# A change to a kernel

A Trainium2 kernel in raw Bass. Each change is traced through the code before it is run; then its result is given, and at the end why.

## The inputs

From the reference program:

~~~python
D_MODEL = 1024
BATCH = 1
SEQ = 512
DEPTH = 2
PLE_DIM = 256
A_HEADS = 8
A_HEAD_DIM = 64
IDX_HEADS = 4
IDX_DIM = 64
TOPK_MAX = 256
B_HEADS = 8
B_NOPE = 64
B_ROPE = 32
B_V = 64
Q_LORA = 384
KV_LORA = 256
C_CH = 512
CONV_W = 31
N_BRANCH = 3
BRANCH_W = 512
FF = (8 * D_MODEL + 3 * 256 - 1) // (3 * 256) * 256
ROPE_THETA = 10000.0
Q_BLOCK = 128
LN_EPS = 1e-5
RMS_EPS = 1e-6
ALPHA = (2 * DEPTH) ** 0.25
OUT_SCALE = (8 * DEPTH) ** -0.25
IN_SIZES = (A_HEADS * A_HEAD_DIM, A_HEAD_DIM, A_HEAD_DIM,
            IDX_HEADS * IDX_DIM, IDX_DIM, IDX_HEADS,
            Q_LORA, KV_LORA, B_ROPE,
            2 * C_CH,
            N_BRANCH * D_MODEL)
IN_SPLITS = tuple(int(v) for v in np.cumsum(IN_SIZES)[:-1])
N_IN = int(sum(IN_SIZES))
kernel_name = "hybrid_dsa_mla_conformer_deepnorm"
_drawn_inputs = setup_inputs
def setup_inputs(seed: int = 0) -> dict:
    key = jax.random.key(seed)
    ks = jax.random.split(key, 24)
    f32 = jnp.float32
    nrm = lambda k, shp, sc: jax.random.normal(k, shp, f32) * sc
    L, D = DEPTH, D_MODEL
    offset = jax.random.randint(ks[2], (BATCH, 1), 0, SEQ, dtype=jnp.int32)
    return {
        "x": nrm(ks[0], (BATCH, SEQ, D), 1.0),
        "p": nrm(ks[1], (DEPTH, BATCH, SEQ, PLE_DIM), 1.0),
        "positions": offset + jnp.arange(SEQ, dtype=jnp.int32)[None, :],
        "w_in": nrm(ks[3], (L, D, N_IN), D ** -0.5),
        "b_gate": nrm(ks[4], (L, N_BRANCH, D), 0.02),
        "q_norm_g": 1.0 + nrm(ks[5], (L, Q_LORA), 0.02),
        "w_uq": nrm(ks[6], (L, Q_LORA, B_HEADS * (B_NOPE + B_ROPE)), Q_LORA ** -0.5),
        "kv_norm_g": 1.0 + nrm(ks[7], (L, KV_LORA), 0.02),
        "w_ukv": nrm(ks[8], (L, KV_LORA, B_HEADS * (B_NOPE + B_V)), KV_LORA ** -0.5),
        "conv_w": nrm(ks[9], (L, CONV_W, C_CH), CONV_W ** -0.5),
        "conv_b": nrm(ks[10], (L, C_CH), 0.02),
        "conv_ln_g": 1.0 + nrm(ks[11], (L, C_CH), 0.02),
        "conv_ln_b": nrm(ks[12], (L, C_CH), 0.02),
        "w_branch": nrm(ks[13], (L, N_BRANCH, BRANCH_W, D), BRANCH_W ** -0.5 * OUT_SCALE),
        "w_out": nrm(ks[14], (L, D, D), D ** -0.5 * OUT_SCALE),
        "ln1_g": 1.0 + nrm(ks[15], (L, D), 0.02),
        "ln1_b": nrm(ks[16], (L, D), 0.02),
        "w_ffn_in": nrm(ks[17], (L, D, 2 * FF), D ** -0.5),
        "w_ffn_out": nrm(ks[18], (L, FF, D), FF ** -0.5 * OUT_SCALE),
        "w_ple_gate": nrm(ks[19], (L, D, D), D ** -0.5),
        "w_ple_proj": nrm(ks[20], (L, PLE_DIM, D), PLE_DIM ** -0.5 * OUT_SCALE),
        "ln2_g": 1.0 + nrm(ks[21], (L, D), 0.02),
        "ln2_b": nrm(ks[22], (L, D), 0.02),
    }
def setup_inputs(seed=0):
    import zlib
    import numpy as np
    out = dict(_drawn_inputs(seed))
    spreads = {}
    factors = {'b_gate': 8.0,
     'q_norm_g': 8.0,
     'w_uq': 3.286,
     'kv_norm_g': 8.0,
     'conv_b': 8.0,
     'conv_ln_g': 8.0,
     'conv_ln_b': 8.0}
    for name, (base, spread) in spreads.items():
        noise = np.random.default_rng([zlib.crc32(name.encode()), seed]).standard_normal(out[name].shape)
        drawn = base * np.exp(spread * noise) if base else spread * noise
        out[name] = __import__('jax').numpy.asarray(drawn.astype(out[name].dtype))
    for name, factor in factors.items():
        out[name] = (out[name] * factor).astype(out[name].dtype)
    return out
~~~

## The kernel

This version passes the check below. Parts that the changes do not touch are left out, as marked.

~~~python
from contextlib import ExitStack
import numpy as np
import concourse.bass as bass
from concourse import mybir
ALU = mybir.AluOpType
ACT = mybir.ActivationFunctionType
F32 = mybir.dt.float32
F32R = mybir.dt.float32r
I32 = mybir.dt.int32
P = 128
D = 1024
S = 512
L = 2
NT = S // P
DK = D // P
PLE = 256
AH, AD = 8, 64
IH, ID = 4, 64
TOPK = min(256, S // 4)
BH, BN, BR, BV = 8, 64, 32, 64
BQ = BN + BR
QL, KVL = 384, 256
CC, CW = 512, 31
CK = CC // P
FF = (8 * D + 3 * 256 - 1) // (3 * 256) * 256
FK = FF // P
# ... lines 27 to 37 left out
C_CKV = C_CQ + QL
C_KR = C_CKV + KVL
# ... lines 40 to 45 left out
TOKEN_GROUPS = [("idx", 452, 2, 4), ("cq", 416, 2, 4), ("ckv", 256, 4, 2), ("qa", 512, 2, 4)]
TOKEN_GROUPS += [("uq", 192, 3, 1)] * 4 + [("ukv", 512, 2, 1)] * 2
G_KI, G_KA, G_VA, G_WI = 256, 320, 384, 448
T_CONV = 14
T_U = T_CONV + 4
T_GATE = T_U + 6 + 4
GATES = 3 * DK
T_BR = T_GATE + GATES
T_OUT = T_BR + 12
T_PP = T_OUT + DK
# ... lines 56 to 63 stand in the diff
WS = 4
STAT = (0, 6)
FIRST = 452
EARLY = 2
START = 1
# ... lines 69 to 75 left out
UNITS = 2 * AH * NT
# ... lines 77 to 85 left out
SELECT_ROUNDS, SELECT_FRONT = TOPK // 8, 12
SELECT = [(k, part, qt) for k in range(SELECT_ROUNDS) for part in range(2) for qt in range(NT - 1, 0, -1)]
SELECT_LATE = SELECT[6 * SELECT_FRONT:]
# ... lines 89 to 99 left out
    steps = [("rope", 0), ("prep", ("B", 0))]
# ... lines 101 to 136 left out
BANKED = list(BANK_AT)
# ... lines 138 to 143 left out
def ready_at(unit):
    half = UNITS // 2
# ... lines 146 to 150 left out
for _q, _after in enumerate(([("tile", T_CONV + 2)], [("first half", T_CONV + 3)], [("tile", T_CONV + 3)])):
    FRONT += [("scratch", SCRATCH_T + IH * _q + _h) for _h in range(IH)] + _after
FRONT += [("tile", t) for t in range(T_U, T_GATE)]
CONV_PLACE = {}
# ... lines 155 to 161 stand in the diff
VS_PG = VS_LN1 + V_LN1
VS_FI = VS_PG + 2 * V_PG
VS_LN2 = VS_FI + FK // 2 * V_FI
V_LAYER = VS_LN2 + V_LN2
class Steps:
    def __init__(self, engine, semaphore):
        self.engine, self.semaphore, self.base, self.n = engine, semaphore, 0, 0
    def stage(self, base):
        self.base, self.n = base, 0
    def done(self, instruction):
        instruction.then_inc(self.semaphore, 1)
        self.n += 1
    def wait(self, back=0):
        self.engine.wait_ge(self.semaphore, self.base + (self.n - back))
    def end(self, name, n):
        assert self.n == n, f"{name} has {self.n} steps"
def build(nc, x_t, ple_t, pos, freq, weights, params, out):
    with ExitStack() as ctx:
# ... lines 180 to 182 left out
        def sem(name):
            return ctx.enter_context(nc.semaphore(name))
        xh = sb("xh", 0, [P, DK, S], F32R)
        xl = sb("xl", 16384, [P, DK, S], F32R)
        wraw = sb("wraw", 32768, [P, 2, TILE])
        wh = sb("wh", 40960, [P, WS, TILE], F32R)
        wl = sb("wl", 57344, [P, WS, TILE], F32R)
        ident = sb("ident", 73728, [P, P])
        ones_d = sb("ones_d", 74240, [P, P])
# ... lines 192 to 241 left out
        hh = sb("hh", A0 + 0, [P, FK, S], F32R)
        hl = sb("hl", A0 + 45056, [P, FK, S], F32R)
# ... lines 244 to 248 left out
        sums = [sb("sums0", A0 + 34368, [P, 2, S]), sb("sums1", A0 + 106496, [P, 2, S])]
        sq = [sb("sq0", A0 + 54848, [P, 2, S]), sb("sq1", A0 + 110592, [P, 2, S])]
        ones_1 = sb("ones_1", A0 + 127520, [P, P])
# ... lines 252 to 256 left out
        eps_ln = small[:, 24:25]
        warm = small[:, 25:26]
        mean4, var4, scale4 = small[:, 48:52], small[:, 52:56], small[:, 56:60]
# ... lines 260 to 264 left out
        psum = ctx.enter_context(nc.psum_tensor("banks", [P, 8, 512], F32))
        raw_loaded = [sem("raw_loaded0"), sem("raw_loaded1")]
        hi_ready, lo_ready, tile_used = sem("hi_ready"), sem("lo_ready"), sem("tile_used")
# ... lines 268 to 272 left out
        par_loaded, ple_loaded, out_stored = sem("par_loaded"), sem("ple_loaded"), sem("out_stored")
# ... lines 274 to 284 left out
        conv_done, stat_ready, centered_c, squared_c, sd_c, z_conv, th_ready, y2_ready = (
            sem("conv_done"), sem("stat_ready"), sem("centered_c"), sem("squared_c"), sem("sd_c"), sem("z_conv"),
            sem("th_ready"), sem("y2_ready"))
        y_high, y_low, branch_out, merged, merged_high, merged_low = (
            sem("y_high"), sem("y_low"), sem("branch_out"), sem("merged"), sem("merged_high"), sem("merged_low"))
        u_ready, shift_sum, shift_ready, shifted, squared, sum_ready, sq_summed = (
            sem("u_ready"), sem("shift_sum"), sem("shift_ready"), sem("shifted"), sem("squared"), sem("sum_ready"),
            sem("sq_summed"))
# ... lines 293 to 298 stand in the diff
            sem("p_high"), sem("p_low"), sem("pp_out"), sem("ple_th"), sem("h_done"), sem("ffn_th"), sem("ffn_s"),
            sem("ffn_high"))
        vec = sem("vec")
        passed = sem("passed")
        def width(qt):
# ... lines 304 to 309 stand in the diff
            return hconv[:, j, CW - 1:CW - 1 + S]
        def column(name, j):
            return par[:, PAR[name] + j:PAR[name] + j + 1]
        block = ctx.enter_context(nc.Block())
        @block.sync
        def _(sp):
            for t in range(2):
                sp.dma_start(wraw[:, t, :], weights[t]).then_inc(raw_loaded[t], 16)
                for j in range(2 * t, DK if t else 2):
                    sp.dma_start(u[:, j], x_t[:, j]).then_inc(x_loaded[j], 16)
            sp.wait_ge(first_low, 1)
            def load(t, tile):
                sp.wait_ge(lo_ready, tile - 1)
                sp.dma_start(wraw[:, t, :], weights[bass.ds(tile, 1)].rearrange("a p n -> (a p) n")).then_inc(
                    raw_loaded[t], 16)
# ... lines 325 to 334 stand in the diff
            nc.gpsimd.memset(causal[:], 0.0).then_inc(zeroed, 1)
            nc.gpsimd.memset(ones_d[:], 1.0 / D).then_inc(consts_ready, 1)
            nc.gpsimd.memset(ones_c[:], 1.0 / CC).then_inc(consts_ready, 1)
            nc.gpsimd.memset(ones_1[:], 1.0).then_inc(consts_ready, 1)
            nc.gpsimd.memset(eps_ln, LN_EPS).then_inc(consts_ready, 1)
# ... lines 340 to 363 left out
        for g, (name, ncol, nk, tiles) in enumerate(TOKEN_GROUPS):
# ... lines 365 to 372 left out
        def _(act):
# ... lines 374 to 388 left out
            def attention(layer, first):
                units, turns = layer * UNITS, layer * TURNS
                def arrived(kind, n, part=""):
                    act.wait_ge(turned, turns + (TURN_AT[(kind, n, part)] + 1))
# ... lines 393 to 428 left out
                for kind, n in STEPS:
# ... lines 430 to 448 left out
                    elif kind == "slot" and n in Y_SPLIT:
                        c = Y_SPLIT[n]
                        if c == 0:
# ... lines 452 to 475 stand in the diff
            act.wait_ge(raw_loaded[0], 16)
            nc.scalar.activation(wh[:, 0, 0:FIRST], wraw[:, 0, 0:FIRST], ACT.Copy).then_inc(first_high, 1)
            input_high(0)
            nc.scalar.activation(wh[:, 0, FIRST:TILE], wraw[:, 0, FIRST:TILE], ACT.Copy).then_inc(hi_ready, 1)
# ... lines 480 to 490 left out
            for layer in range(L):
                first = layer * TILES
                for kind, n in FRONT:
                    if kind == "first half":
                        continue
                    if kind == "tile":
# ... lines 497 to 503 stand in the diff
                                ple_loaded, 16)
                        if n in tile_group:
                            g, k = tile_group[n]
                            name, ncol, _, tiles = TOKEN_GROUPS[g]
                            if k == tiles - 1:
                                act.wait_ge(tile_used, first + (n + 1 + START))
# ... lines 510 to 601 left out
                for k in range(DK):
# ... lines 603 to 605 left out
                    elif k == 0:
                        act.wait_ge(h_done, layer * (DK + FK) + 2)
                    gate(T_PG + k, first, 2 + k // 2 * 2 % 6 + k % 2, th[:, k % 2, :], 0.0, ple_th)
                with act.Fori(0, FK // 2) as i:
                    for c in range(2):
                        high(T_FI + 2 * c + LEAD, first + i * 4)
                        act.wait_ge(h_done, layer * (DK + FK) + i * 2 + (DK + c + 1))
                        gate(T_FI + 2 * c, first + i * 4, 4 + 2 * c, th[:, c, :], 0.0, ffn_th)
                        high(T_FI + 2 * c + 1 + LEAD, first + i * 4)
# ... lines 615 to 638 stand in the diff
                nc.tensor.matmul(out, wh_, xh_, start=start, stop=False)
                nc.tensor.matmul(out, wh_, xl_, start=False, stop=False)
                return nc.tensor.matmul(out, wl_, xh_, start=False, stop=stop)
            def arrived(t, first):
                pe.wait_ge(lo_ready, first + (t + 1))
            def project(t, first, src_h, src_l, nk, outs, ready=None, ks=None):
# ... lines 645 to 648 left out
                lw = wl[:, t % WS, 0:nk * n].rearrange("p (k n) -> p k n", k=nk)
                for c, bank in enumerate(outs):
                    for k in ks:
                        if ready is not None and c == 0:
                            ready(k)
                        last = three(psum[:, bank, :], h[:, k, c * P:c * P + P], lw[:, k, c * P:c * P + P],
# ... lines 655 to 657 left out
            def group(t, layer, first):
                g, part = tile_group[t]
                name, ncol, nk, tiles = TOKEN_GROUPS[g]
                if part == 0:
                    if g >= 2:
                        pe.wait_ge(group_out, layer * 40 + 4 * (g - 1))
                    if g == 4:
                        pe.wait_ge(scratch_act, layer * SCRATCH + SCRATCH)
# ... lines 666 to 672 stand in the diff
                src_h, src_l, k0 = (xh, xl, 0) if g < 4 else (ch, cl, 0 if name == "uq" else 3)
                h = wh[:, t % WS, 0:nk * ncol].rearrange("p (k n) -> p k n", k=nk)
                lw = wl[:, t % WS, 0:nk * ncol].rearrange("p (k n) -> p k n", k=nk)
# ... lines 676 to 683 stand in the diff
                        th_, tl_ = src_h[:, k0 + k, b * P:b * P + P], src_l[:, k0 + k, b * P:b * P + P]
                        nc.tensor.matmul(o, th_, h[:, kk], start=(k == 0), stop=False)
# ... lines 686 to 691 stand in the diff
                if 4 <= n - 4 < SCRATCH_T:
                    pe.wait_ge(c_low, layer * 5 + (n - 7))
# ... lines 694 to 717 left out
            def attention(layer, first):
# ... lines 719 to 779 left out
                for kind, n in STEPS:
# ... lines 781 to 802 left out
                    elif kind == "value":
                        value(n)
# ... lines 805 to 838 stand in the diff
                    arrived(T_PP + q, first)
                    if q == 0:
# ... lines 841 to 844 left out
                lw = wl[:, q % WS, 0:4 * P].rearrange("p (k n) -> p k n", k=2)
                for k in range(2):
                    last = three(psum[:, 4 + 2 * (q % 2) + c, :], h[:, k, c * P:c * P + P], lw[:, k, c * P:c * P + P],
# ... lines 848 to 851 left out
            pe.sem_inc(tile_used, START)
            pe.wait_ge(consts_ready, 8)
            for _ in range(14):
                nc.tensor.matmul(psum[:, 7, 0:P], ones_c[:], ident[:], start=True, stop=True)
            pe.sem_inc(passed, 1)
            for layer in range(L):
                first = layer * TILES
# ... lines 859 to 864 stand in the diff
                        j, value = CONV_PLACE[n]
                        if n == T_CONV:
# ... lines 867 to 871 left out
                        half = {"first half": range(DK // 2), "tile": range(DK // 2 if n == T_CONV + 3 else 0, DK)}[kind]
# ... lines 873 to 881 left out
                for q in range(12):
# ... lines 883 to 899 left out
                    src_l = yl[2][:, :, CW - 1:CW - 1 + S] if br == 2 else yl[br]
# ... lines 901 to 903 left out
                def side_by_side(t, bank, src_h, src_l, ready):
                    for c in range(2):
                        arrived(t + c, first)
                    for kk in range(DK):
                        ready(kk)
                        cols = slice(kk * P, kk * P + P)
                        for c in range(2):
                            last = three(psum[:, bank + c, :], wh[:, (t + c) % WS, cols], wl[:, (t + c) % WS, cols],
                                         src_h[:, kk], src_l[:, kk], kk == 0, kk == DK - 1)
                            if kk == DK - 1:
                                last.then_inc(tile_used, 1)
# ... lines 915 to 924 stand in the diff
                norm(layer, 0, lambda: embedding(0, 0, layer, first), lambda: embedding(0, 1, layer, first))
                for q in range(1, 4):
# ... lines 927 to 933 stand in the diff
                    if k == 6:
                        pe.wait_ge(ple_th, layer * DK + (2 + 2))
                    side_by_side(T_PG + k, 2 + k % 6, xh, xl, x_block if k == 0 else lambda kk: None)
                pe.wait_ge(ple_th, layer * DK + (6 + 2))
                pe.sem_inc(passed, 1)
                with pe.Fori(0, FK // 2) as i:
                    for c in range(2):
# ... lines 941 to 954 stand in the diff
            steps = Steps(dve, vec)
            def rope(x, heads, half, c0, dst, done, count):
                x1, x2 = x[:, :, :, 0:half], x[:, :, :, half:2 * half]
                c = cos[:, :, c0:c0 + half].unsqueeze(2).to_broadcast([P, NT, heads, half])
# ... lines 959 to 1025 left out
            def attention(layer, last_conv_input):
# ... lines 1027 to 1088 left out
                for slot in range(UNITS + NORM_LAG):
# ... lines 1090 to 1105 left out
                    if slot == KEEP_SLOT:
                        steps.wait()
                        steps.done(v.tensor_scalar(keep_bias[:], work[:], -2e38, NEG, ALU.is_gt, ALU.mult))
                    if slot == KA_SLOT:
                        dve.wait_ge(ka_high, layer + 1)
                        v.tensor_tensor(ka_l[:], ka_t[:], ka_h[:].bitcast(F32), ALU.subtract).then_inc(ka_ready, 1)
                    if slot in Y_SPLIT:
                        c = Y_SPLIT[slot]
# ... lines 1114 to 1122 stand in the diff
                    v.tensor_tensor(u[:, j], u[:, j], psum[:, 2 + j % 2, :], ALU.add).then_inc(u_ready, 1)
# ... lines 1124 to 1130 stand in the diff
                steps.wait()
                for j in range(4):
                    arrive(j)
                    start(2 * j + 2)
                    start(2 * j + 3)
                    steps.wait()
# ... lines 1137 to 1141 left out
                for j in range(DK):
                    ins = v.scalar_tensor_tensor(u[:, j], psum[:, 0, :], -2.0, u[:, j], ALU.mult, ALU.add)
                    if j < 4:
                        ins.then_inc(shifted, 1)
# ... lines 1146 to 1148 left out
                steps.done(v.tensor_tensor(total, u[:, 0], u[:, 1], ALU.add))
                steps.wait()
# ... lines 1151 to 1157 stand in the diff
                    if j < DK - 1:
                        steps.done(ins)
                        steps.wait()
                    else:
# ... lines 1162 to 1188 stand in the diff
                            steps.wait(back=min(EARLY - 1, DK - 1 - j))
                        v.scalar_tensor_tensor(u[:, j], u[:, j], column(g, j), scale, ALU.mult,
# ... lines 1191 to 1198 stand in the diff
            for layer in range(L):
                first = layer * TILES
# ... lines 1201 to 1362 left out
                with dve.Fori(0, FK // 2) as i:
                    steps.stage(layer * V_LAYER + i * V_FI + VS_FI)
                    for c in range(2):
# ... lines 1366 to 1368 left out
                        steps.wait()
                        dve.wait_ge(tile_used, first + i * 4 + (T_FI + 2 * c + 2 + START))
                        v.tensor_tensor(tc, tc, psum[:, 5 + 2 * c, :], ALU.mult).then_inc(ffn_s, 1)
                        dve.wait_ge(ffn_high, layer * FK + i * 2 + (c + 1))
                        hhj, hlj = [a[:, bass.ds(i * 2 + c, 1), :].rearrange("p a n -> p (a n)") for a in (hh, hl)]
                        v.scalar_tensor_tensor(hlj, tc, 0.5, hhj.bitcast(F32), ALU.mult,
# ... lines 1375 to 1381 stand in the diff
def token_tiles(w, ncol, nk):
    k = w.shape[0] // P
    a = w.reshape(k // nk, nk, P, ncol).transpose(0, 2, 1, 3).reshape(k // nk, P, nk * ncol)
# ... lines 1385 to 1388 left out
def weight_tiles(w_in, w_uq, w_ukv, w_branch, w_out, w_ffn_in, w_ffn_out, w_ple_gate, w_ple_proj):
# ... lines 1390 to 1393 left out
    tiles = [token_tiles(idx, 452, 2), token_tiles(cq, 416, 2), token_tiles(cols(C_CKV, C_KR), 256, 4),
# ... lines 1395 to 1406 left out
    tiles.append(feature_tiles(w_out, P))
    tiles.append(padded(feature_tiles(w_ple_proj, 2 * P)))
    tiles.append(feature_tiles(w_ple_gate, P))
# ... lines 1410 to 1420 stand in the diff
           w_branch, w_out, ln1_g, ln1_b, w_ffn_in, w_ffn_out, w_ple_gate, w_ple_proj, ln2_g, ln2_b):
    import concourse.bacc as bacc
# ... lines 1423 to 1429 left out
    tiles = np.concatenate([weight_tiles(*[w[i] for w in ws]) for i in range(L)], axis=0)
# ... lines 1431 to 1448 left out
    args = [nc.dram_tensor(n, a.shape, mybir.dt.from_np(a.dtype), kind="ExternalInput").ap()
            for n, a in arrays.items()]
    args.append(nc.dram_tensor("out", _OUT, F32, kind="ExternalOutput").ap())
# ... lines 1452 to 1455 left out
~~~

## The check

Each version is built for the chip and then run in the instruction-level simulator with its race detector on. The run must end, and the outputs must be finite and agree with the reference within bounds. A version can fail by a data race, a semaphore race, a deadlock, NaN or inf, wrong values, a read of memory that it has not written, or a refusal by the build. The simulator fills memory that was never written with NaN and refuses most reads of bytes that still belong to an earlier tile.

## Change 1, to the kernel above

~~~diff
--- before.py
+++ after.py
@@ -56,8 +56,17 @@
 T_PG = T_PP + 4
 T_FI = T_PG + DK
 T_FO = T_FI + 2 * FK
-PARTS = -(-FK // DK)
-TILES = T_FO + PARTS * DK
+HALVES = 2
+HALF = S // HALVES
+WHOLE = DK - 2
+DOWN = [(j, k, None) for j in range(WHOLE) for k in range(FK)]
+DOWN += [(j, k, half) for half in range(HALVES) for j in range(WHOLE, DK) for k in range(FK)]
+DOWN_TILES = -(-len(DOWN) // DK)
+DOWN_AT = {(j, half): n for n, (j, k, half) in enumerate(DOWN) if k == FK - 1}
+SQUARES_AT = {11: (0, 1, 2, 3), 14: (4,), 17: (5,)}
+SUMS_AT, SPREAD_AT = DOWN_AT[(DK - 1, 0)] + 10, DOWN_AT[(DK - 1, 0)] + 22
+OTHER_AT = 5
+TILES = T_FO + DOWN_TILES
 assert TILES % 4 == 0
 TILE = 1024
 LEAD = 3
@@ -155,7 +164,7 @@
 for _j in range(CK):
     for _v in range(2):
         CONV_PLACE[(T_CONV if _j < 2 else T_U + 2) + 2 * _j + _v] = (_j, _v)
-V_FRONT, V_ATTN, V_CONV, V_LN1, V_LN2, V_PG, V_FI = 133 - len(SELECT_LATE), 121 + UNITS + len(SELECT_LATE), 5, 37, 21, 8, 2
+V_FRONT, V_ATTN, V_CONV, V_LN1, V_LN2, V_PG, V_FI = 133 - len(SELECT_LATE), 121 + UNITS + len(SELECT_LATE), 5, 37, 33, 8, 2
 VS_ATTN = V_FRONT
 VS_CONV = VS_ATTN + V_ATTN
 VS_LN1 = VS_CONV + V_CONV
@@ -293,6 +302,7 @@
         mean_ready, sq_ready, var_ready, warmed, sd_ready, diag_ready, spread, mean_spread = (
             sem("mean_ready"), sem("sq_ready"), sem("var_ready"), sem("warmed"), sem("sd_ready"), sem("diag_ready"),
             sem("spread"), sem("mean_spread"))
+        u_half, sq_half, sq_half_summed = sem("u_half"), sem("sq_half"), sem("sq_half_summed")
         z_ready, x_high, x_ready, z_full = (
             sem("z_ready"), sem("x_high"), sem("x_ready"), sem("z_full"))
         p_high, p_low, pp_out, ple_th, h_done, ffn_th, ffn_s, ffn_high = (
@@ -304,6 +314,12 @@
             return (qt + 1) * P
         def wide(qt):
             return sum(width(q) for q in range(1, qt))
+        def split_at(layer, n, half=0):
+            return layer * 3 * DK + DK * (n + half)
+        def stat(layer, n, half=0):
+            return layer * (1 + HALVES) + n + half
+        def columns_of(half):
+            return slice(HALF * half, HALF * half + HALF)
         def gate_at(g, j):
             return (ga, gb)[g][:, j] if g < 2 else gc[j // 4][:, j % 4]
         def conv(j):
@@ -325,10 +341,11 @@
             with sp.Fori(1, L * TILES // 2) as m:
                 for t in range(2):
                     load(t, m * 2 + t)
-            for j in range(DK):
-                sp.wait_ge(z_full, j + 1)
-                sp.dma_start(out[:, j], u[:, j]).then_inc(out_stored, 16)
-            sp.wait_ge(out_stored, 16 * DK)
+            for half in range(HALVES):
+                for j in range(DK):
+                    sp.wait_ge(z_full, DK * half + j + 1)
+                    sp.dma_start(out[:, j, columns_of(half)], u[:, j, columns_of(half)]).then_inc(out_stored, 16)
+            sp.wait_ge(out_stored, 16 * DK * HALVES)
         @block.gpsimd
         def _(pool):
             nc.gpsimd.memset(ident[:], 0.0).then_inc(zeroed, 1)
@@ -452,24 +469,35 @@
                             act.wait_ge(turn_out, turns + (TURN_AT[("prep", ("A", 3), "")] + 1))
                         nc.scalar.activation(yh[1][:, c], yb[:, c], ACT.Copy).then_inc(y_high, 1)
             def squares(layer, n, j):
-                x0 = layer * 16 + 8 * n
+                x0 = layer * (DK + WHOLE) + DK * n
                 if j < 4:
                     act.wait_ge(shifted, layer * 8 + (4 * n + j + 1))
                 else:
                     act.wait_ge(u_ready, x0 + (j + 1 + 2))
                 if j >= 3:
-                    act.wait_ge(sq_summed, layer * 14 + (7 * n + j - 2))
+                    act.wait_ge(sq_summed, layer * (DK - 1 + WHOLE - 1) + ((DK - 1) * n + j - 2))
                 dst = sums[n][:, 1] if j == 0 else sq[n][:, j % 2]
                 nc.scalar.activation(dst, u[:, j], ACT.Square).then_inc(squared, 1)
-            def deviation(layer, n):
-                act.wait_ge(warmed, layer * 2 + (n + 1 + START))
+            def squares_of_half(layer, j, half):
+                act.wait_ge(u_half, layer * 2 * HALVES + (2 * half + j - WHOLE + 1))
+                act.wait_ge(sq_summed, layer * (DK - 1 + WHOLE - 1) + (DK - 1 + j - 2))
+                nc.scalar.activation(sq[1][:, j % 2, columns_of(half)], u[:, j, columns_of(half)],
+                                     ACT.Square).then_inc(sq_half, 1)
+            def deviation(layer, n, half=None):
+                at = stat(layer, n, half or 0)
+                var = var4 if half is None else var4[:, 2 * half:2 * half + 2]
+                act.wait_ge(warmed, at + (1 + START))
                 nc.scalar.activation(warm, eps_ln, ACT.Sqrt).then_inc(warmed, 1)
-                act.wait_ge(var_ready, layer * 2 + (n + 1))
-                nc.scalar.activation(var4, var4, ACT.Sqrt, bias=eps_ln).then_inc(sd_ready, 1)
-            def norm_high(layer, n, j):
-                act.wait_ge(z_ready, layer * 16 + (8 * n + j + 1))
-                nc.scalar.activation(xh[:, j], u[:, j], ACT.Identity,
-                                     bias=column(("l1b", "l2b")[n], j)).then_inc(x_high, 1)
+                act.wait_ge(var_ready, at + 1)
+                nc.scalar.activation(var, var, ACT.Sqrt, bias=eps_ln).then_inc(sd_ready, 1)
+            def norm_high(layer, n, j, half=None):
+                act.wait_ge(z_ready, split_at(layer, n, half or 0) + (j + 1))
+                c = slice(0, S) if half is None else columns_of(half)
+                bias = column(("l1b", "l2b")[n], j)
+                if n == 1 and layer == L - 1:
+                    nc.scalar.activation(u[:, j, c], u[:, j, c], ACT.Identity, bias=bias).then_inc(z_full, 1)
+                else:
+                    nc.scalar.activation(xh[:, j, c], u[:, j, c], ACT.Identity, bias=bias).then_inc(x_high, 1)
             def input_high(j):
                 act.wait_ge(x_loaded[j], 16)
                 nc.scalar.activation(xh[:, j], u[:, j], ACT.Copy).then_inc(x_high, 1)
@@ -497,7 +525,7 @@
                         if layer == 0 or n > 0:
                             high(n + LEAD, first)
                         if n == 1:
-                            act.wait_ge(x_ready, layer * 16 + DK)
+                            act.wait_ge(x_ready, split_at(layer, 0) + DK)
                             act.dma_start(par[:], params[layer]).then_inc(
                                 par_loaded, 16)
                             act.dma_start(praw[:], ple_t[layer]).then_inc(
@@ -615,24 +643,26 @@
                         act.wait_ge(ffn_s, layer * FK + i * 2 + (c + 1 + 2))
                         nc.scalar.activation(hh[:, bass.ds(i * 2 + c, 1), :].rearrange("p a n -> p (a n)"),
                                              th[:, c, :], ACT.Copy, scale=0.5).then_inc(ffn_high, 1)
-                for k in range(PARTS * DK):
+                for k in range(DOWN_TILES):
                     if T_FO + k + LEAD < TILES or layer < L - 1:
                         high(T_FO + k + LEAD, first)
-                    j = k // PARTS
-                    if k % PARTS == 0 and j >= 4:
-                        for jj in range(4) if j == 4 else range(j - 1, j):
-                            squares(layer, 1, jj)
-                squares(layer, 1, DK - 1)
-                deviation(layer, 1)
+                    for jj in SQUARES_AT.get(k, ()):
+                        squares(layer, 1, jj)
+                    for half in range(HALVES):
+                        for j in range(WHOLE, DK):
+                            if k == -(-(DOWN_AT[(j, half)] + 1) // DK):
+                                squares_of_half(layer, j, half)
+                    if k == DOWN_TILES - 5:
+                        deviation(layer, 1, 0)
+                    if k >= DOWN_TILES - 4:
+                        for j in range(2 * (k - DOWN_TILES + 4), 2 * (k - DOWN_TILES + 4) + 2):
+                            norm_high(layer, 1, j, 0)
+                squares_of_half(layer, DK - 1, 1)
+                deviation(layer, 1, 1)
                 if layer < L - 1:
                     high(LEAD, first + TILES)
-                    for j in range(DK):
-                        norm_high(layer, 1, j)
-                else:
-                    for j in range(DK):
-                        act.wait_ge(z_ready, layer * 16 + (DK + j + 1))
-                        nc.scalar.activation(u[:, j], u[:, j], ACT.Identity,
-                                             bias=column("l2b", j)).then_inc(z_full, 1)
+                for j in range(DK):
+                    norm_high(layer, 1, j, 1)
         @block.tensor
         def _(pe):
             def three(out, wh_, wl_, xh_, xl_, start, stop):
@@ -666,7 +696,7 @@
                         pe.wait_ge(c_low, layer * 5 + 5)
                     if g == 5:
                         pe.wait_ge(conv_in, layer * CK + 2)
-                if layer == 0 and t == 0:
+                if t == 0:
                     pe.wait_ge(first_low, 1)
                 else:
                     arrived(t, first)
@@ -676,8 +706,8 @@
                 for kk in range(nk):
                     k = nk * part + kk
                     if g == 0:
-                        pe.wait_ge(x_ready, layer * 16 + (k + 1))
-                        if layer == 0 and k == 1:
+                        pe.wait_ge(x_ready, k + 1)
+                        if k == 1:
                             arrived(t, first)
                     for b in range(NT):
                         o = psum[:, 4 * (g % 2) + b, 0:ncol]
@@ -686,6 +716,29 @@
                         nc.tensor.matmul(o, th_, lw[:, kk], start=False, stop=False)
                         last = nc.tensor.matmul(o, tl_, h[:, kk], start=False, stop=(k == nk * tiles - 1))
                 last.then_inc(tile_used, 1)
+            def index_by_halves(layer, first):
+                name, ncol, nk, tiles = TOKEN_GROUPS[0]
+                for half in range(HALVES):
+                    for t in range(tiles):
+                        if half == 0:
+                            arrived(t, first)
+                        h = wh[:, t % WS, 0:nk * ncol].rearrange("p (k n) -> p k n", k=nk)
+                        lw = wl[:, t % WS, 0:nk * ncol].rearrange("p (k n) -> p k n", k=nk)
+                        for kk in range(nk):
+                            k = nk * t + kk
+                            pe.wait_ge(x_ready, split_at(layer - 1, 1, half) + (DK + k + 1))
+                            for b in range(2 * half, 2 * half + 2):
+                                o = psum[:, b, 0:ncol]
+                                th_, tl_ = xh[:, k, b * P:b * P + P], xl[:, k, b * P:b * P + P]
+                                nc.tensor.matmul(o, th_, h[:, kk], start=(k == 0), stop=False)
+                                nc.tensor.matmul(o, th_, lw[:, kk], start=False, stop=False)
+                                last = nc.tensor.matmul(o, tl_, h[:, kk], start=False, stop=(k == nk * tiles - 1))
+                        if half == 1:
+                            last.then_inc(tile_used, 1)
+                        elif t == 0:
+                            half_sums(layer - 1, 1)
+                        elif t == 1:
+                            half_spread(layer - 1, 1)
             def scratch(n, layer):
                 if n >= 4:
                     pe.wait_ge(scratch_act, layer * SCRATCH + (n - 3))
@@ -805,34 +858,63 @@
                     elif kind == "out":
                         pe.wait_ge(value_out, units + (8 * n + 8))
                         turn_blocks("out", n, "", [ystage[:, n % 2, b, :] for b in range(NT)], P)
-            def down(t, part, first, bank, start, stop):
-                arrived(t, first)
-                blocks = min(DK, FK - part * DK)
-                for b in range(blocks):
-                    k, c = part * DK + b, slice(b * P, b * P + P)
-                    last = three(psum[:, bank, :], wh[:, t % WS, c], wl[:, t % WS, c], hh[:, k], hl[:, k],
-                                 start and b == 0, stop and b == blocks - 1)
-                last.then_inc(tile_used, 1)
+            def by_token(bank, block, blocks):
+                for i, b in enumerate(blocks):
+                    last = nc.tensor.matmul(bank[:, i:i + 1], block[:, b * P:b * P + P], ones_d[:, 0:1], start=True,
+                                            stop=True)
+                return last
+            def half_sums(layer, half):
+                at, c, blocks = stat(layer, 1, half), columns_of(half), range(2 * half, 2 * half + 2)
+                by_mean, by_square = [psum[:, 2 + 2 * half, 2 * i:2 * i + 2] for i in range(2)]
+                pe.wait_ge(sum_ready, at + 1)
+                by_token(by_mean, sums[1][:, 0], blocks).then_inc(mean_ready, 1)
+                pe.wait_ge(sq_half_summed, layer * 2 * HALVES + (2 * half + 2))
+                by_token(by_square, sums[1][:, 1], blocks).then_inc(sq_ready, 1)
+                nc.tensor.matmul(psum[:, STAT[1], c], ones_d[:], sums[1][:, 0, c], start=True,
+                                 stop=True).then_inc(mean_spread, 1)
+            def half_spread(layer, half):
+                c = columns_of(half)
+                pe.wait_ge(diag_ready, stat(layer, 1, half) + 1)
+                nc.tensor.matmul(psum[:, STAT[1] + 1, c], ones_1[:], sums[1][:, 1, c], start=True,
+                                 stop=True).then_inc(spread, 1)
+            def down(layer, first):
+                x0 = layer * (DK + WHOLE) + DK
+                for n, (j, k, half) in enumerate(DOWN):
+                    t, c = T_FO + n // DK, slice(n % DK * P, n % DK * P + P)
+                    if n % DK == 0:
+                        arrived(t, first)
+                    if k == 0:
+                        if half != 1:
+                            pe.wait_ge(u_ready, x0 + (j + 1))
+                    if j == 0 and k % DK == 0:
+                        pe.wait_ge(h_done, layer * (DK + FK) + (DK + min(k + DK, FK) + 2))
+                    if half is None:
+                        bank, src_h, src_l = psum[:, 2 + j % 2, :], hh[:, k], hl[:, k]
+                    else:
+                        bank = psum[:, 2 + 2 * half + j % 2, 0:HALF]
+                        src_h, src_l = hh[:, k, columns_of(half)], hl[:, k, columns_of(half)]
+                    last = three(bank, wh[:, t % WS, c], wl[:, t % WS, c], src_h, src_l, k == 0, k == FK - 1)
+                    if n % DK == DK - 1 or n == len(DOWN) - 1:
+                        last.then_inc(tile_used, 1)
+                    if n == DOWN_AT[(3, None)]:
+                        shift(layer, 1)
+                    if n == SUMS_AT:
+                        half_sums(layer, 0)
+                    if n == SPREAD_AT:
+                        half_spread(layer, 0)
             def shift(layer, n):
                 pe.wait_ge(shift_sum, layer * 2 + (n + 1))
                 nc.tensor.matmul(psum[:, 0, :], ones_c[:], sums[n][:, 0], start=True, stop=True).then_inc(shift_ready, 1)
-            def norm(layer, n, before=None, between=None):
+            def norm(layer, n, before, between):
                 mean, scale, by_mean, by_square = [psum[:, b, :] for b in (STAT[n], STAT[n] + 1, STAT[n] + 1, 2)]
-                def by_token(bank, block):
-                    for b in range(NT):
-                        last = nc.tensor.matmul(bank[:, b:b + 1], block[:, b * P:b * P + P], ones_d[:, 0:1], start=True,
-                                                stop=True)
-                    return last
-                if before is not None:
-                    before()
-                pe.wait_ge(sum_ready, layer * 2 + (n + 1))
-                by_token(by_mean, sums[n][:, 0]).then_inc(mean_ready, 1)
-                pe.wait_ge(sq_summed, layer * 14 + 7 * (n + 1))
-                by_token(by_square, sums[n][:, 1]).then_inc(sq_ready, 1)
+                before()
+                pe.wait_ge(sum_ready, stat(layer, n) + 1)
+                by_token(by_mean, sums[n][:, 0], range(NT)).then_inc(mean_ready, 1)
+                pe.wait_ge(sq_summed, layer * (DK - 1 + WHOLE - 1) + (DK - 1) * (n + 1))
+                by_token(by_square, sums[n][:, 1], range(NT)).then_inc(sq_ready, 1)
                 nc.tensor.matmul(mean, ones_d[:], sums[n][:, 0], start=True, stop=True).then_inc(mean_spread, 1)
-                if between is not None:
-                    between()
-                pe.wait_ge(diag_ready, layer * 2 + (n + 1))
+                between()
+                pe.wait_ge(diag_ready, stat(layer, n) + 1)
                 nc.tensor.matmul(scale, ones_1[:], sums[n][:, 1], start=True, stop=True).then_inc(spread, 1)
             def embedding(q, c, layer, first):
                 if c == 0:
@@ -859,6 +941,9 @@
                 for kind, n in FRONT:
                     if kind == "scratch":
                         scratch(n, layer)
+                    elif layer > 0 and n < TOKEN_GROUPS[0][3]:
+                        if n == 0:
+                            index_by_halves(layer, first)
                     elif n in tile_group:
                         group(n, layer, first)
                     else:
@@ -915,10 +1000,10 @@
                 for k in range(DK):
                     if k < 2:
                         if k == 0:
-                            pe.wait_ge(u_ready, layer * 16 + 2)
+                            pe.wait_ge(u_ready, layer * (DK + WHOLE) + 2)
                             side_by_side(T_OUT, 2, mh, ml, merged_block)
                         continue
-                    pe.wait_ge(u_ready, layer * 16 + (k + 1))
+                    pe.wait_ge(u_ready, layer * (DK + WHOLE) + (k + 1))
                     project(T_OUT + k, first, mh, ml, DK, [2 + k % 2])
                     if k == 3:
                         shift(layer, 0)
@@ -927,7 +1012,7 @@
                     for c in range(2):
                         embedding(q, c, layer, first)
                 def x_block(kk):
-                    pe.wait_ge(x_ready, layer * 16 + (DK + kk + 1))
+                    pe.wait_ge(x_ready, split_at(layer, 0) + (DK + kk + 1))
                 for k in range(0, DK, 2):
                     if k == 2:
                         pe.wait_ge(pp_out, layer * DK + DK)
@@ -941,14 +1026,10 @@
                         pe.wait_ge(ffn_s, layer * FK + i * 2 + (c + 1))
                         project(T_FI + 2 * c, first + i * 4, xh, xl, DK, [4 + 2 * c])
                         project(T_FI + 2 * c + 1, first + i * 4, xh, xl, DK, [5 + 2 * c])
-                for j in range(DK):
-                    pe.wait_ge(u_ready, layer * 16 + (DK + j + 1))
-                    for part in range(PARTS):
-                        pe.wait_ge(h_done, layer * (DK + FK) + (DK + min(DK * (part + 1), FK) + 2))
-                        down(T_FO + PARTS * j + part, part, first, 2 + j % 2, part == 0, part == PARTS - 1)
-                    if j == 3:
-                        shift(layer, 1)
-                norm(layer, 1)
+                down(layer, first)
+                if layer == L - 1:
+                    half_sums(layer, 1)
+                    half_spread(layer, 1)
         @block.vector
         def _(dve):
             v = nc.vector
@@ -1114,9 +1195,82 @@
                         dve.wait_ge(y_high, layer * 12 + (c + 1))
                         v.tensor_tensor(yl[1][:, c], yb[:, c], yh[1][:, c].bitcast(F32), ALU.subtract).then_inc(y_low, 1)
                 steps.end("V_ATTN", V_ATTN)
+            def norm_by_halves(layer, add_square):
+                total, squares = sums[1][:, 0], sums[1][:, 1]
+                x0, summed = layer * 2 * HALVES, layer * (DK - 1 + WHOLE - 1) + DK - 1
+                def arrive(j, half):
+                    c = columns_of(half)
+                    dve.wait_ge(tile_used, first + (T_FO + DOWN_AT[(j, half)] // DK + 1 + START))
+                    v.tensor_tensor(u[:, j, c], u[:, j, c], psum[:, 2 + 2 * half + j % 2, 0:HALF],
+                                    ALU.add).then_inc(u_half, 1)
+                    dve.wait_ge(u_half, x0 + (2 * half + j - WHOLE + 1))
+                    ins = v.tensor_tensor(total[:, c], total[:, c], u[:, j, c], ALU.add)
+                    if j < DK - 1:
+                        steps.done(ins)
+                        steps.wait()
+                    else:
+                        ins.then_inc(sum_ready, 1)
+                def add_square_of(j, half):
+                    c, at = columns_of(half), 2 * half + j - WHOLE
+                    dve.wait_ge(sq_half, x0 + (at + 1))
+                    if at == 0:
+                        dve.wait_ge(sq_summed, summed + (WHOLE - 1))
+                    else:
+                        dve.wait_ge(sq_half_summed, x0 + at)
+                    v.tensor_tensor(squares[:, c], squares[:, c], sq[1][:, j % 2, c], ALU.add).then_inc(
+                        sq_half_summed, 1)
+                def chain(half, other):
+                    at, c, pair = stat(layer, 1, half), columns_of(half), slice(2 * half, 2 * half + 2)
+                    by_mean, by_square = [psum[:, 2 + 2 * half, 2 * i:2 * i + 2] for i in range(2)]
+                    mean, scale = psum[:, STAT[1], c], psum[:, STAT[1] + 1, c]
+                    z0 = split_at(layer, 1, half)
+                    def center(j):
+                        steps.done(v.tensor_tensor(u[:, j, c], u[:, j, c], mean, ALU.subtract))
+                    dve.wait_ge(mean_ready, at + 1)
+                    steps.done(v.tensor_copy(mean4[:, pair], by_mean))
+                    steps.wait()
+                    steps.done(v.tensor_tensor(scale4[:, pair], mean4[:, pair], mean4[:, pair], ALU.mult))
+                    steps.wait()
+                    dve.wait_ge(sq_ready, at + 1)
+                    v.tensor_tensor(var4[:, pair], by_square, scale4[:, pair], ALU.subtract).then_inc(var_ready, 1)
+                    dve.wait_ge(mean_spread, at + 1)
+                    for j in range(EARLY):
+                        center(j)
+                    dve.wait_ge(sd_ready, at + 1)
+                    steps.done(v.reciprocal(scale4[:, pair], var4[:, pair]))
+                    steps.wait()
+                    v.tensor_tensor(squares[:, c].rearrange("p (t x) -> p t x", t=2),
+                                    ident[:].unsqueeze(1).to_broadcast([P, 2, P]),
+                                    scale4[:, pair].unsqueeze(2).to_broadcast([P, 2, P]), ALU.mult).then_inc(diag_ready, 1)
+                    dve.wait_ge(spread, at + 1)
+                    for j in range(DK + 1):
+                        if j < DK:
+                            if j >= EARLY:
+                                steps.wait(back=min(EARLY - 1, DK - 1 - j))
+                            v.scalar_tensor_tensor(u[:, j, c], u[:, j, c], column("l2g", j), scale, ALU.mult,
+                                                   ALU.mult).then_inc(z_ready, 1)
+                            if j + EARLY < DK:
+                                center(j + EARLY)
+                        if j >= 1 and layer < L - 1:
+                            dve.wait_ge(x_high, z0 + (DK + j))
+                            v.scalar_tensor_tensor(xl[:, j - 1, c], u[:, j - 1, c], column("l2b", j - 1),
+                                                   xh[:, j - 1, c].bitcast(F32), ALU.add, ALU.subtract).then_inc(x_ready, 1)
+                        if j == OTHER_AT:
+                            steps.wait()
+                            other()
+                add_square(WHOLE - 1)
+                for j in range(WHOLE, DK):
+                    arrive(j, 0)
+                for j in range(WHOLE, DK):
+                    add_square_of(j, 0)
+                chain(0, lambda: arrive(WHOLE, 1))
+                arrive(DK - 1, 1)
+                for j in range(WHOLE, DK):
+                    add_square_of(j, 1)
+                chain(1, lambda: None)
             def norm(layer, n, start, tile):
-                x0, g, b = layer * 16 + 8 * n, ("l1g", "l2g")[n], ("l1b", "l2b")[n]
-                last = n == 1 and layer == L - 1
+                x0, g, b = layer * (DK + WHOLE) + DK * n, ("l1g", "l2g")[n], ("l1b", "l2b")[n]
+                summed = layer * (DK - 1 + WHOLE - 1) + (DK - 1) * n
                 total, squares = sums[n][:, 0], sums[n][:, 1]
                 def arrive(j):
                     dve.wait_ge(tile_used, first + (tile(j) + 1 + START))
@@ -1124,7 +1278,7 @@
                 def add_square(j):
                     dve.wait_ge(squared, x0 + (j + 1))
                     if j > 1:
-                        dve.wait_ge(sq_summed, layer * 14 + (7 * n + j - 1))
+                        dve.wait_ge(sq_summed, summed + (j - 1))
                     v.tensor_tensor(squares, squares, sq[n][:, j % 2], ALU.add).then_inc(sq_summed, 1)
                 start(0)
                 start(1)
@@ -1151,7 +1305,7 @@
                 for j in (2, 3):
                     steps.done(v.tensor_tensor(total, total, u[:, j], ALU.add))
                     steps.wait()
-                for j in range(4, DK):
+                for j in range(4, (DK, WHOLE)[n]):
                     arrive(j)
                     dve.wait_ge(u_ready, x0 + (j + 1 + 2))
                     ins = v.tensor_tensor(total, total, u[:, j], ALU.add)
@@ -1162,27 +1316,30 @@
                         ins.then_inc(sum_ready, 1)
                     for k in {4: (1, 2, 3), 5: (4,), 6: (5, 6), 7: (7,)}[j]:
                         add_square(k)
+                if n == 1:
+                    norm_by_halves(layer, add_square)
+                    return
                 mean, scale, by_mean, by_square = [psum[:, b, :] for b in (STAT[n], STAT[n] + 1, STAT[n] + 1, 2)]
                 def center(j):
                     steps.done(v.tensor_tensor(u[:, j], u[:, j], mean, ALU.subtract))
-                dve.wait_ge(mean_ready, layer * 2 + (n + 1))
+                dve.wait_ge(mean_ready, stat(layer, n) + 1)
                 steps.done(v.tensor_copy(mean4, by_mean[:, 0:NT]))
                 steps.wait()
                 steps.done(v.tensor_tensor(scale4, mean4, mean4, ALU.mult))
                 steps.wait()
-                dve.wait_ge(sq_ready, layer * 2 + (n + 1))
+                dve.wait_ge(sq_ready, stat(layer, n) + 1)
                 v.tensor_tensor(var4, by_square[:, 0:NT], scale4, ALU.subtract).then_inc(var_ready, 1)
-                dve.wait_ge(sd_ready, layer * 2 + (n + 1))
+                dve.wait_ge(sd_ready, stat(layer, n) + 1)
                 steps.done(v.reciprocal(scale4, var4))
                 steps.wait()
                 v.tensor_tensor(squares.rearrange("p (t x) -> p t x", t=NT),
                                 ident[:].unsqueeze(1).to_broadcast([P, NT, P]),
                                 scale4.unsqueeze(2).to_broadcast([P, NT, P]), ALU.mult).then_inc(diag_ready, 1)
-                dve.wait_ge(mean_spread, layer * 2 + (n + 1))
+                dve.wait_ge(mean_spread, stat(layer, n) + 1)
                 for j in range(EARLY):
                     center(j)
                 steps.wait()
-                dve.wait_ge(spread, layer * 2 + (n + 1))
+                dve.wait_ge(spread, stat(layer, n) + 1)
                 for j in range(DK + 1):
                     if j < DK:
                         if j >= EARLY:
@@ -1191,8 +1348,8 @@
                                                ALU.mult).then_inc(z_ready, 1)
                         if j + EARLY < DK:
                             center(j + EARLY)
-                    if 1 <= j <= DK and not last:
-                        dve.wait_ge(x_high, x0 + (DK + j))
+                    if 1 <= j <= DK:
+                        dve.wait_ge(x_high, split_at(layer, n) + (DK + j))
                         v.scalar_tensor_tensor(xl[:, j - 1], u[:, j - 1], column(b, j - 1), xh[:, j - 1].bitcast(F32),
                                                ALU.add, ALU.subtract).then_inc(x_ready, 1)
             dve.sem_inc(passed, 1)
@@ -1375,7 +1532,7 @@
                                                ALU.subtract).then_inc(h_done, 1)
                 steps.end("V_FI", V_FI)
                 steps.stage(layer * V_LAYER + VS_LN2)
-                norm(layer, 1, lambda j: None, lambda j: T_FO + PARTS * j + PARTS - 1)
+                norm(layer, 1, lambda j: None, lambda j: T_FO + DOWN_AT[(j, None)] // DK)
                 steps.end("V_LN2", V_LN2)
 def padded(tiles):
     return np.concatenate([tiles, np.zeros(tiles.shape[:2] + (TILE - tiles.shape[2],), tiles.dtype)], axis=2)
@@ -1410,11 +1567,10 @@
     fi = feature_tiles(w_ffn_in, P)
     for j in range(FK):
         tiles += [fi[j:j + 1], fi[FK + j:FK + j + 1]]
-    down = w_ffn_out.reshape(FK, P, DK, P).transpose(2, 1, 0, 3)
-    for j in range(DK):
-        for part in range(PARTS):
-            blocks = down[j, :, part * DK:part * DK + DK]
-            tiles.append(padded(blocks.reshape(1, P, -1)))
+    down = w_ffn_out.reshape(FK, P, DK, P).transpose(2, 0, 1, 3)
+    blocks = [down[j, k] for j, k, _ in DOWN]
+    blocks += [np.zeros_like(blocks[0])] * (DK * DOWN_TILES - len(blocks))
+    tiles.append(np.stack(blocks).reshape(DOWN_TILES, DK, P, P).transpose(0, 2, 1, 3).reshape(DOWN_TILES, P, DK * P))
     return np.concatenate(tiles, axis=0)
 _OUT = (P, DK, S)
 def kernel(x, p, positions, w_in, b_gate, q_norm_g, w_uq, kv_norm_g, w_ukv, conv_w, conv_b, conv_ln_g, conv_ln_b,
~~~

### Trace

**Step 1. Hunks in order.**
- Constants: `PARTS` goes. `HALVES`, `WHOLE`, `DOWN`, `DOWN_TILES`, `DOWN_AT`, `SQUARES_AT`, `SUMS_AT`, `SPREAD_AT` and `OTHER_AT` arrive; `TILES` changes.
- `V_LN2` goes from 21 to 33.
- Semaphores `u_half`, `sq_half`, `sq_half_summed`; helpers `split_at`, `stat`, `columns_of`.
- sync: output stored by halves, 16 waits on `z_full`.
- ACT: `squares` recounted, `squares_of_half` new, `deviation` and `norm_high` take a half, `x_ready` wait recounted, tail loop rewritten.
- - PE: `group` for layer 0 only, `index_by_halves`, `half_sums`, `half_spread`, a flat `down`.
- DVE: `norm_by_halves`; `norm` stops at `WHOLE` when n=1.
- Host: down weights packed in `DOWN` order.

**Step 2. Numbers.** FF = 8959//768*256 = 2816, so FK = 22. T_FI = 84 and T_FO = 128. `DOWN` has 6*22 + 2*2*22 = 220 blocks, so `DOWN_TILES` = 28 and `TILES` = 156, divisible by 4. `DOWN_AT` for whole j: 21, 43, 65, 87, 109, 131; (6,0) 153; (7,0) 175; (6,1) 197; (7,1) 219. The closing tiles are 2, 5, 8, 10, 13, 16, 19, 21, 24, 27. `SUMS_AT` = 185 and `SPREAD_AT` = 197. The host pads 4 zero blocks to 224 and lays each tile out as [P, 8*128]. PE reads column block n % 8, which agrees.

**Step 3. Does the V_LN2 count hold?** The old printed n=1 steps are 1+2+3 for sums, 3 small ones and 8 centers: 17 of 21, so 4 are in unprinted lines. New: 4+1+2+2 = 9, plus one `steps.done` for j=6 per half (2), plus 2*(3+8) = 22. The sum is 33, matching the constant.

**Step 4. Are u_ready and the PSUM banks sound in `down`?** u_ready now gains 8+6 = 14 per layer, with the old offset of 2. Block (6,0) begins at n=132 and waits x0+7, which is arrive(4), the last reader of bank 2. (7,0) begins at n=154 and waits x0+8, arrive(5), which needs tile 16, closed at n=135. Half 1 uses banks 4 and 5, last read by the FFN; `h_done` up to 22 was awaited at j=0, k=16. Nothing wrong is found.

**Step 5. Do the early squares block?** ACT at k=11 runs squares(3), waiting for add_square(1), which DVE issues after arrive(4), tile 13. ACT has already issued `high` for tile 14, so PE can get there. squares(4) at k=14 needs tile 13, and squares(5) at k=17 needs tile 16. sq_summed gains 7+5 = 12 per layer, as the formulas say. These close.

**Step 6. First half up to the deviation.** `-(-(DOWN_AT + 1) // DK)` gives k=20 for (6,0), 22 for (7,0), 25 for (6,1) and 28 for (7,1). 28 lies outside the loop, so the call after it covers that one. At k=23 ACT waits in `deviation(layer, 1, 0)` with tiles up to 26 issued. PE reaches n=185 in tile 23: `sum_ready` comes from arrive(7,0), tile 21, and `sq_half_summed` from the squares of k=20 and 22. At n=197 (tile 24) `half_spread` waits `diag_ready`, which follows the sqrt at k=23. So chain(0) reaches its loop.

**Step 7. Is bank 2 shared unsafely in `half_sums`?** `by_mean, by_square = [psum[:, 2 + 2 * half, 2 * i:2 * i + 2] ...]` puts both in one bank. PE raises `mean_ready` and goes on to write by_square after a wait on `sq_half_summed`. DVE's `tensor_copy(mean4[:, pair], by_mean)` starts on `mean_ready`. Both squares are issued on DVE ahead of that copy, so no wait makes PE's by_square writes follow it. The Trainium skill's PSUM page says two engines in one bank and quadrant at once collide even at disjoint columns. The old code had these in separate banks (7 and 2). This is a possible overlap that depends on timing: the copy may also start after the short matmuls have ended.

**Step 8. Can chain(0) finish in layer 0?** DVE iteration j multiplies u[j], then for j >= 1 and layer < L-1 runs `dve.wait_ge(x_high, z0 + (DK + j))`. With z0 = 8 that is 16+j. Sixteen increments come from the input and the first norm, so j=3 needs 19, the third half-0 increment: `norm_high(layer, 1, 2, 0)`.

ACT issues norm_high for j = 0, 1 at k=24 and for j = 2, 3 at k=25. Within one k the order is `high`, whole squares, `squares_of_half`, `deviation`, `norm_high`. At k=25 `squares_of_half(layer, 6, 1)` comes first, and it waits `act.wait_ge(u_half, layer * 2 * HALVES + (2 * half + j - WHOLE + 1))`, which is 3.

Who raises u_half to 3? Increments 1 and 2 are arrive(6,0) and arrive(7,0). The third is arrive(6,1), which is `other()` in chain(0), run at `if j == OTHER_AT`, with `OTHER_AT` = 5. That is after DVE's x_high waits of j=1 to 5.

So DVE at j=3 waits for ACT's norm_high(2). ACT waits, one instruction earlier in its stream, for DVE's arrive at j=5. DVE passes j=1 and j=2 with the two increments of k=24, then stops. Neither stream can move, since each engine waits in its own program order.

**Step 9. Could anything else release it?** The only printed u_half increments are in `norm_by_halves.arrive`. Printed x_high increments are `input_high` and `norm_high`, all on ACT, and the old count x0 + DK + j had the same 16 in hand. `high` at k=25 concerns next-layer tile 0 and gives neither. In the last layer DVE skips the x_high wait, but layer 0 comes first.

**Step 10. Remaining places.** Output stores wait z_full 1 to 16 in the order ACT raises them. `index_by_halves` waits split_at(0,1,half)+8+k+1 = 17+k for half 0 and 25+k for half 1, matching 8 x_ready increments per half. Its half 0 uses banks 0 and 1, `half_sums(layer - 1, 1)` banks 4 and 6, `half_spread(layer - 1, 1)` bank 7, and half 1 banks 2 and 3. sq[1] columns of the two halves are disjoint. These look sound, but layer 1 is not reached.

**Step 11. Weighing.** The cycle of step 8 is met on every schedule, at tile 25 of layer 0's down projection. The bank 2 overlap of step 7 comes a little earlier in time but is only possible. The forecast is a hang: ACT on u_half 3 and DVE on x_high 19, with a PSUM conflict as the second possibility.

Verdict before the run: it deadlocks (chance of passing: 4 in 100).

### Result

The version failed with a data race.

~~~text
PsumBankConflict: PSUM bank conflict (core 0): PE WRITE(banks) and the earlier DVE READ(banks) both use PSUM bank 2, partitions 0-31, and nothing orders them: the earlier instruction is DVE instruction #877 and engine PE is only synchronized with DVE instructions through #876.
Prior Instruction I-12838 : DVE TensorCopy wait:S[mean_ready]>=2 out=[dt.float32@sb_small_62_set+48:[[256, 128], [1, 2]]] in=[dt.float32@banks_set+1024:[[4096, 128], [1, 2]]]  update:S[vec]++1
Current Instruction I-6724 :  PE Matmult wait:S[sq_half_summed]>=2 out=[dt.float32@banks_set+1026:[[4096, 128], [1, 1]]] in=[dt.float32@sb_ones_d_55_set:[[128, 128], [1, 1]], dt.float32@sb_sums1_117_set+512:[[1024, 128], [1, 128]]] start_tensor_calc=True stop_tensor_calc=True tile_size=(128, 128) tile_position=(0, 0) 
~~~

## Trying a fix

Step 7 found it: PE I-6724 writes `by_square` in bank 2 at +1026, ordered through DVE #876 only, while #877 reads `by_mean` at +1024. Each sum needs its own bank. Step 8's hidden cycle on `u_half` and `x_high` needs `other()` sooner, at `OTHER_AT` 2.

~~~diff
--- before.py
+++ after.py
@@ -66,5 +66,5 @@
 SQUARES_AT = {11: (0, 1, 2, 3), 14: (4,), 17: (5,)}
 SUMS_AT, SPREAD_AT = DOWN_AT[(DK - 1, 0)] + 10, DOWN_AT[(DK - 1, 0)] + 22
-OTHER_AT = 5
+OTHER_AT = 2
 TILES = T_FO + DOWN_TILES
 assert TILES % 4 == 0
@@ -866,5 +866,5 @@
             def half_sums(layer, half):
                 at, c, blocks = stat(layer, 1, half), columns_of(half), range(2 * half, 2 * half + 2)
-                by_mean, by_square = [psum[:, 2 + 2 * half, 2 * i:2 * i + 2] for i in range(2)]
+                by_mean, by_square = [psum[:, 2 + 2 * half + i, 0:2] for i in range(2)]
                 pe.wait_ge(sum_ready, at + 1)
                 by_token(by_mean, sums[1][:, 0], blocks).then_inc(mean_ready, 1)
@@ -1222,5 +1222,5 @@
                 def chain(half, other):
                     at, c, pair = stat(layer, 1, half), columns_of(half), slice(2 * half, 2 * half + 2)
-                    by_mean, by_square = [psum[:, 2 + 2 * half, 2 * i:2 * i + 2] for i in range(2)]
+                    by_mean, by_square = [psum[:, 2 + 2 * half + i, 0:2] for i in range(2)]
                     mean, scale = psum[:, STAT[1], c], psum[:, STAT[1] + 1, c]
                     z0 = split_at(layer, 1, half)
~~~

Banks 3 and 5 were last read by `arrive(7, half)`, before `sum_ready`, so both are free. At j=2 DVE needs only the two `x_high` increments of k=24, then tile 24, which needs nothing further from ACT; `u_half` 3 then frees k=25. `V_LN2` stays 33, and the centers stay covered by `steps.wait`. The remaining risk is an overlap in layer 1, never reached so far, or one resting on left-out lines. Chance of passing: 82 in 100.

The patched version passed the check.

The run confirms that the patched version is free of the bank conflict and completes both layers; it was not run on a chip. The patch cures the fault. "Each sum needs its own bank" is too strict: a wait that orders PE's `by_square` writes and DVE's `by_mean` copy, either way round, would also remove the fault. No run tested `OTHER_AT` alone. "needs `other()` sooner" is too strong: moving ACT's `squares_of_half(layer, 6, 1)` behind `norm_high(layer, 1, 4, 0)` would also break the cycle. With the patch, half 0's multiplications from j=3 on come after the wait for tile 24.

## Why change 1 failed

The rule that decides the case is in the Trainium skill's PSUM page: accesses of two engines to one bank and quadrant must be ordered, disjoint columns included. Before the change these lines were protected because by_mean stood in bank 7 and by_square in bank 2, so PE's second write never met DVE's read of the first.

A chip can be harmed too: both accesses can start once #876 ends, and the PSUM page reports `PSUM_COLLISION` and wrong data for a matmul write against a VectorE read, when they coincide.

The trace in hindsight. Step 7 found the pair, the lines and the missing wait, then weakened it to "a possible overlap that depends on timing", and step 11 ranked it below the hang. That assumed that the checker needs an overlap in time. The message objects that "nothing orders them", so an unordered pair of two engines in one bank and quadrant fails whatever the timing. PE reaches it at `SUMS_AT`, n=185, before the hang of step 8. Step 10 is false where it passes bank 4 as sound: `half_sums(layer - 1, 1)` and chain(1) put the same unordered pair there for half 1. Step 1's "`group` for layer 0 only" holds for the idx group alone, since layer 1 still calls `group` for the later groups; nothing in the forecast rests on it.

Step 8's cycle recounts correctly, but no run showed it, because the race stopped the failing version first. The patched version lacks it: with `OTHER_AT` = 2, DVE's last wait for ACT before `other()` is for `x_high` 18, which ACT reaches at k=24, before it waits for `u_half` 3 at k=25.

To carry over. When a change puts two small PSUM results into one bank and quadrant, check that another engine's read of the first and TensorE's write of the second are ordered, either way round; a missing order is already a failure under the race detector and outranks a later deadlock.
